# A change to a kernel

A Trainium2 kernel in Tile. Each change is traced through the code before it is run; then its result is given, and at the end why.

## The inputs

From the reference program:

~~~python
D_MODEL = 1024
BATCH = 1
SEQ = 512
DEPTH = 2
GRID_W = 64
CTX_LEN = 256
N_MIXERS = 2
BLK = 128
WINDOW = 128
ROPE_BASE = 10000.0
EPS = 1e-6
NEG_INF = -1e30
A_HEADS = 16
A_KV_HEADS = 4
A_GROUP = A_HEADS // A_KV_HEADS
A_HEAD_DIM = 64
A_WIDTH = A_HEADS * A_HEAD_DIM
A_KV_WIDTH = A_KV_HEADS * A_HEAD_DIM
A_IN = A_WIDTH + 2 * A_KV_WIDTH + A_WIDTH
B_HEADS = 16
B_NOPE = 64
B_ROPE = 32
B_V = 64
B_Q_RANK = 256
B_KV_RANK = 128
B_WIDTH = B_HEADS * B_V
B_IN = B_Q_RANK + B_KV_RANK + B_ROPE + B_WIDTH
DEPTH_2 = 1
NA_W = D_MODEL // 2
NA_HEAD_DIM = 64
NA_HEADS = NA_W // NA_HEAD_DIM
NA_KH = 8
NA_KW = 16
ML_W = D_MODEL // 2
ML_HEADS = 4
ML_HEAD_DIM = ML_W // ML_HEADS
MIX_W = NA_W + ML_W
ML_CHUNK = 64
CONV_W = 5
IN_SPLITS = (NA_W,) * 4 + (ML_W,) * 5 + (ML_HEADS,) * 4
IN_W = 4 * NA_W + 5 * ML_W + 4 * ML_HEADS
_drawn_inputs = setup_inputs
def setup_inputs(seed=0):
    out = dict(first_inputs(seed))
    for name, value in second_inputs(seed + 1).items():
        if name != "x":
            out[name + "_2"] = value
    return out
def setup_inputs(seed=0):
    import zlib
    import numpy as np
    out = dict(_drawn_inputs(seed))
    spreads = {}
    factors = {'norm_g_0': 8.0,
     'ada_b_0': 3.476,
     'a_sinks_0': 8.0,
     'norm_g_1': 8.0,
     'ada_b_1': 4.908,
     'b_q_norm_1': 8.0,
     'b_kv_norm_1': 8.0,
     'final_g': 2.801,
     'b_ada_2': 4.155,
     'norm_w_2': 2.695,
     'conv_b_2': 58.921,
     'rpb_2': 8.0,
     'ml_norm_w_2': 3.666}
    for name, (base, spread) in spreads.items():
        noise = np.random.default_rng([zlib.crc32(name.encode()), seed]).standard_normal(out[name].shape)
        drawn = base * np.exp(spread * noise) if base else spread * noise
        out[name] = __import__('jax').numpy.asarray(drawn.astype(out[name].dtype))
    for name, factor in factors.items():
        out[name] = (out[name] * factor).astype(out[name].dtype)
    return out
~~~

## The kernel

This version passes the check below. Parts that the changes do not touch are left out, as marked.

~~~python
from collections import deque
from contextlib import ExitStack
from itertools import chain, islice
import numpy as np
import concourse.bass as bass
import concourse.tile as tile
from concourse import mybir
from concourse._compat import with_exitstack
F32 = mybir.dt.float32
F32R = mybir.dt.float32r
I32 = mybir.dt.int32
AF = mybir.ActivationFunctionType
ALU = mybir.AluOpType
AX = mybir.AxisListType
PSUM = bass.MemoryType.PSUM
DRAM = bass.MemoryType.DRAM
P = 128
D = 1024
T = 512
C = 256
TC = T + C
KT = D // P
EPS = 1e-6
NEG = -1e30
MAGIC = float(0x5F3759DF)
URGENT = 300
NWL = 4
YB = (6, 5, 6, 4)
ADA0 = (1, 1, 1, 0, 1, 1, 1, 6)
WOP = 600
ADA1 = (0, 2, 2, 2, 1, 2, 2, 1)
U1 = (0, 0, 0, 1, 1, 1, 1, 0)
BH = ((4, 0), (0, 1), (2.6, 10.4))
AH = ((2, 2, 0, 0, 0, 0), (0, 0, 0, 2, 1, 1))
V_G0, V_B0, V_G1, V_B1, V_G2, V_B2, V_C, V_CC, V_C2 = 0, 8, 32, 40, 64, 72, 96, 104, 112
NV1 = 120
U_BIN, U_CB, U_CW, U_ML, U_QN, U_KN = 0, 36, 44, 84, 88, 90
NV2 = 91
def fv(ap):
    return ap.bitcast(F32)
@with_exitstack
def hybrid_dit_kernel(ctx: ExitStack, tc: tile.TileContext, A: dict, out: bass.AP):
    nc = tc.nc
    V, S, G, PE = nc.vector, nc.scalar, nc.gpsimd, nc.tensor
    cp = ctx.enter_context(tc.tile_pool(name="cp", bufs=1))
    sb = ctx.enter_context(tc.tile_pool(name="sb", bufs=2))
    ps = ctx.enter_context(tc.tile_pool(name="ps", bufs=2, space=PSUM))
    dr = ctx.enter_context(tc.tile_pool(name="dr", bufs=1, space=DRAM))
    yb = [YB[0]]
    spaces, home = {}, {}
    def open_space(name, tags, side="left"):
        st = ExitStack()
        pool = st.enter_context(tc.tile_pool(name=name, bufs=2, side=side, reuse_waits="tile"))
        spaces[name] = (st, [tag for tag, n, bufs in tags])
        for tag, n, bufs in tags:
            assert tag not in home, tag
            home[tag] = pool
            pool.tile([P, n], F32, tag=tag, name=f"{name}_{tag}", bufs=bufs)
    def close_space(*names):
        for name in names:
            st, tags = spaces.pop(name)
            st.close()
            for tag in tags:
                del home[tag]
    n_ = [0]
    def t_(shape, dt, tag, bufs=None, pool=sb):
        n_[0] += 1
        return pool.tile(list(shape), dt, tag=tag, name=f"{tag}_{n_[0]}", bufs=bufs)
    def w_(shape, dt, tag, bufs=None):
        return t_(shape, dt, tag, bufs, home[tag])
    scores = {}
    def open_scores(single):
        if scores:
            scores.pop("st").close()
        scores["st"] = st = ExitStack()
        scores["pool"] = st.enter_context(tc.tile_pool(name=f"ps{single}", bufs=2, space=PSUM))
    def spt():
        return t_([P, 1024], F32, "s", 2, scores["pool"])
    def sp1():
        return t_([P, 512], F32, "s1", 4, scores["pool"])
    def tpt(shape=(P, 512)):
        return t_(shape, F32, "t", 2, ps)
    def opt(shape=(P, 512)):
        return t_(shape, F32, "o", 1, ps)
    wide = [2, 0]
    def acc(shape=(P, 512)):
        wide[1] += 1
        ring = ("a", "ao", "asos", "at")[wide[0]]
        turn = ring[wide[1] % len(ring)]
        if turn == "t":
            return tpt(shape)
        if turn == "s":
            return spt()[:, 0:shape[1]]
        return opt(shape) if turn == "o" else t_(shape, F32, "acc", 1, ps)
    def dram(shape, name):
        return dr.tile(list(shape), F32, tag=name, name=name)
    open_scores(0)
    ident = t_([P, P], F32, "ident", 1, cp)
    nc.sync.dma_start(out=ident, in_=A["ident"])
    v1 = t_([P, NV1], F32, "v1", 1, cp)
    v2 = t_([P, NV2], F32, "v2", 1, cp)
    open_space("start", (("vst", P, 2), ("sc", 24, 1), ("x", D, 6), ("adar", D, 8), ("xT", KT * TC, 1), ("y", 512, YB[0])))
    for src, dst, n in (("vec1", v1, NV1), ("vec2", v2, NV2)):
        st = w_([n, P], F32, "vst", 2)
        nc.scalar.dma_start(out=st, in_=A[src])
        pt = tpt((P, P))
        PE.transpose(out=pt[:, 0:n], in_=st, identity=ident[0:n, 0:n])
        V.tensor_copy(out=dst, in_=pt[:, 0:n])
    sel = t_([P, 2 + 2 * P], F32, "sel", 1, cp)
    nc.scalar.dma_start(out=sel, in_=A["sel"])
    sinkb = t_([P, 16], F32, "sinkb", 1, cp)
    nc.scalar.dma_start(out=sinkb, in_=A["sinks"].partition_broadcast(P))
    nsink = t_([P, 16], F32, "nsink", 1, cp)
    sc = w_([P, 24], F32, "sc", 1)
    S.activation(out=sc, in_=v1[:, V_C:V_C + 24], func=AF.Tanh, scale=0.5)
    V.scalar_tensor_tensor(out=sc, in0=sc, scalar=1.0, in1=v1[:, V_C:V_C + 24], op0=ALU.add, op1=ALU.mult)
    cst = t_([P, KT, 16, 2], F32, "cst", 1, cp)
    cst2 = t_([P, KT, 32], F32, "cst2", 1, cp)
    for r in range(2):
        V.tensor_scalar(out=cst[:, :, :, r],
                        in0=sc[:, 8 * r:8 * r + 8].unsqueeze(2).to_broadcast([P, KT, 16]),
                        scalar1=0.5, scalar2=None, op0=ALU.mult)
    V.tensor_scalar(out=cst2, in0=sc[:, 16:24].unsqueeze(2).to_broadcast([P, KT, 32]),
                    scalar1=0.5, scalar2=None, op0=ALU.mult)
# ... lines 125 to 136 left out
        V.tensor_scalar(out=nv, in0=v, scalar1=-0.5, scalar2=None, op0=ALU.mult)
        j = t_([P, n], I32, f"nw_j{n}", 2)
        V.tensor_scalar(out=j, in0=v.bitcast(I32), scalar1=-0.5, scalar2=MAGIC, op0=ALU.mult, op1=ALU.add)
# ... lines 140 to 142 left out
        for _ in range(3):
# ... lines 144 to 151 left out
    def meansq(x, v):
        sq = t_([P, 2], F32, "sq", 6)
        for h in range(2):
            y = w_([P, 512], F32, "y", yb[0])
            S.activation(out=y, in_=x[:, h * 512:h * 512 + 512], func=AF.Square, scale=float(D ** -0.5),
                         accum_out=sq[:, h:h + 1])
        V.tensor_scalar(out=v, in0=sq[:, 0:1], scalar1=sq[:, 1:2], scalar2=EPS, op0=ALU.add, op1=ALU.add)
    def soon(n=URGENT):
        return tc.high_priority(offset=n)
    def copy(e, out, in_):
        if e is S:
            S.copy(out=out, in_=in_)
        else:
            e.tensor_copy(out=out, in_=in_)
    def split_into(hi, lo, src, he=V, le=G):
        copy(he, hi, src)
        le.tensor_tensor(out=lo, in0=src, in1=fv(hi), op=ALU.subtract)
    def raw_w(ap):
        n = ap.shape[1]
        r = []
        for h in range(2):
            t = t_([P, 4, n], F32, "wr", 3)
            nc.sync.dma_start(out=t, in_=ap[512 * h:512 * h + 512].rearrange("(k p) f -> p k f", p=P))
            r.append(t)
        return r
    w_hi, w_lo = [S], [V]
    def raw_c(ap):
        t = t_([P, KT, P], F32, "wr", 3)
        nc.sync.dma_start(out=t, in_=ap.rearrange("(k p) f -> p k f", p=P))
        return t
    def wsplit(src, shape):
        hi = t_(shape, F32R, "wh", 4)
        lo = t_(shape, F32R, "wl", NWL)
        split_into(hi, lo, src, w_hi[0], w_lo[0])
        return hi, lo
    def split_T(raw, late=False):
        hs = {}
        def at(k):
            i = k // 4
            if i not in hs:
                hs[i] = wsplit(raw[:, 4 * i:4 * i + 4, :], [P, 4, P])
            return hs[i][0][:, k % 4, :], hs[i][1][:, k % 4, :]
        if not late:
            at(0), at(4)
        return at
    def split_N(raw, places=None):
        n = raw[0].shape[2]
        qs = []
        for q in range(4):
            src = raw[q // 2][:, 2 * (q % 2):2 * (q % 2) + 2, :]
            if places is None:
                qs.append(wsplit(src, [P, 2, n]))
            else:
                hi, lo = [places[2 * i + q // 2][:, 2 * (q % 2):2 * (q % 2) + 2, :] for i in range(2)]
                split_into(hi, lo, src, w_hi[0], G)
                qs.append((hi, lo))
        return lambda k: (qs[k // 2][0][:, k % 2, :], qs[k // 2][1][:, k % 2, :])
    def follow(a, b):
        tc.add_manual_dep(a.ins, b.ins.name, mybir.DependencyInfo(
            mybir.DependencyClass.NoSync, mybir.DependencyReason.DATA), reason="order")
    behind, gate_mm = deque(), [None]
    def mm3(o, pairs, first=True, last=True):
        n = len(pairs)
        for i, ((ah, al), (bh, bl)) in enumerate(pairs):
            m = PE.matmul(out=o, lhsT=ah, rhs=bh, start=(first and i == 0), stop=False)
            if behind:
                follow(m, behind.popleft())
            PE.matmul(out=o, lhsT=ah, rhs=bl, start=False, stop=False)
            m = PE.matmul(out=o, lhsT=al, rhs=bh, start=False, stop=(last and i == n - 1))
        return m
    class HT:
        def __init__(self, with_ctx):
            self.lat = t_([P, 2, KT, T], F32R, "hT", 1)
            self.ctx = t_([P, 2, KT, C], F32R, "hTc", 1) if with_ctx else None
        def block(self, part, k0, n, b):
            if b < 4:
                return self.lat[:, part, k0:k0 + n, b * P:(b + 1) * P]
            return self.ctx[:, part, k0:k0 + n, (b - 4) * P:(b - 3) * P]
        def toks(self, k, t0, n):
            if t0 < T:
                return tuple(self.lat[:, i, k, t0:t0 + n] for i in range(2))
            return tuple(self.ctx[:, i, k, t0 - T:t0 - T + n] for i in range(2))
    class Fill:
        def __init__(self):
            self.jobs, self.cur, self.nxt = deque(), None, None
        def add(self, key, cost, job):
            self.jobs.append((key, cost, job))
        def _take(self):
            if not self.jobs:
                return None
            key, cost, job = self.jobs.popleft()
            next(job)
            return [key, cost, job]
# ... lines 245 to 257 left out
        def left(self, key):
            total, upto = 0.0, 0.0
            for j in [j for j in (self.cur, self.nxt) if j] + list(self.jobs):
                total += max(j[1], 0.0)
                if key is None or j[0] == key:
                    upto = total
            return upto
        def until(self, key):
            while any(key is None or j[0] == key for j in [j for j in (self.cur, self.nxt) if j] + list(self.jobs)):
                if self.step() is None:
                    break
    def weave(main, total, fill, key):
        rate = fill.left(key) / total
        owed = 0.0
        for c in main:
            owed += c * rate
            while owed > 0:
                f = fill.step()
                if f is None:
                    break
                owed -= f
        fill.until(key)
    def weave_even(main, total, fill, key):
        owed = 0.0
        for c in main:
            owed += fill.left(key) * min(c / max(total, c), 1.0)
            total -= c
            while owed > 0:
                f = fill.step()
                if f is None:
                    break
                owed -= f
        fill.until(key)
    class Ada:
        def __init__(self, l, w_ap, b_ap, stat, bcol, gcol):
            self.w, self.b, self.stat, self.bcol, self.gcol = w_ap, b_ap, stat, bcol, gcol
            self.mod = t_([P, 16, 2], F32, f"mod{l}", 1, cp)
            self.gs = t_([P, 8, 2], F32, f"gs{l}", 1, cp)
        def rows(self, raw):
            n = raw[0].shape[2]
            o = acc((P, n))
            for r in range(2):
                for j in range(4):
                    PE.matmul(out=o[32 * j:32 * j + 32, :], lhsT=self.stat[:, 4 * r + j], rhs=raw[r][:, j, :],
                              start=(r == 0), stop=(r == 1), tile_position=(0, 32 * j))
            R = t_([P, 512], F32, "adaR", 1)
            with soon():
                S.copy(out=R[:, 0:n], in_=o)
            return R
        def cols(self, raw, c0):
            n = raw[0].shape[2] // P
            R = self.rows(raw)
# ... lines 310 to 322 left out
        def cols2(self, raws, p):
# ... lines 324 to 329 left out
            R = t_([P, 512], F32, "adaR", 1)
# ... lines 331 to 345 left out
        def job_cols(self, n):
            raw = raw_w(self.w[:, n * 256:(n + 1) * 256])
            yield 0
            self.cols(raw, n * 256)
            yield 1.5
        def open_gates(self, n_gates):
            self.gates = [t_([P, D], F32, "gate", 2) for _ in range(n_gates)]
            for gt in self.gates:
                V.tensor_copy(out=gt[0:1, 0:1], in_=self.gs[0:1, 7, 0:1])
                nc.scalar.dma_start(out=gt, in_=self.b[2048:3072].partition_broadcast(P))
        def job_gates(self, n):
            raw = raw_w(self.w[:, 2048 + n * 256:2304 + n * 256])
            yield 0
            R = self.rows(raw)
            for r, gt in enumerate(self.gates):
                pg = acc((P, 256))
                PE.matmul(out=pg, lhsT=sel[:, 2 + r * P:2 + (r + 1) * P], rhs=R[:, 0:256], start=True, stop=True)
                g = gt[:, n * 256:n * 256 + 256]
                V.tensor_tensor(out=g, in0=g, in1=pg, op=ALU.add)
            yield 1.5
# ... lines 366 to 383 left out
    def proj_T(w, ht, t0, n, st=None):
        if st is not None:
            return st[:, t0:t0 + n]
        o = acc((P, n))
        gate_mm[0] = mm3(o, [(w(k), ht.toks(k, t0, n)) for k in range(KT)])
        return o
    def proj_N(w, ht, b, n):
        o = acc((P, n))
        mm3(o, [(ht.toks(k, b * P, P), w(k)) for k in range(KT)])
        return o
    def do_rope(x, tab, mask, r0, r1):
        sh = w_([P, T], F32, "sh", 1)
        V.stream_shuffle(out=sh[r0:r1], in_=x, mask=mask)
        G.tensor_tensor(out=sh[r0:r1], in0=sh[r0:r1], in1=tab[r0:r1, 1], op=ALU.mult)
        V.tensor_tensor(out=x, in0=x, in1=tab[r0:r1, 0], op=ALU.mult)
        V.tensor_tensor(out=x, in0=x, in1=sh[r0:r1], op=ALU.add)
    M16 = [i ^ 16 for i in range(32)]
    M8 = [i ^ 8 for i in range(32)]
    SEGS = [(0, T), (T, C)]
# ... lines 403 to 405 left out
        sg = w_([P, sum(n for _, n in segs)], F32, "sg", bufs)
# ... lines 407 to 419 left out
    def x4(i, shape, dt):
        return t_(shape, dt, f"x4{i}", 1)
    def job_wo(store, w_ap, k0):
        if k0 == 2:
            store.clear()
            store["w"] = [None] * 4
        raw = []
        for k in range(k0, k0 + 2):
            raw.append(t_([P, D], F32, "wr", 3))
            nc.sync.dma_start(out=raw[-1], in_=w_ap[k * P:(k + 1) * P, :])
        for i, r in enumerate(raw):
            if k0 == 0:
                store["w"][i] = [wsplit(r[:, h * 512:h * 512 + 512], [P, 512]) for h in range(2)]
            else:
                hi, lo = x4(2 * i, [P, D], F32R), x4(2 * i + 1, [P, D], F32R)
                store["w"][k0 + i] = [(hi[:, h * 512:h * 512 + 512], lo[:, h * 512:h * 512 + 512]) for h in range(2)]
                for h in range(2):
                    split_into(*store["w"][k0 + i][h], r[:, h * 512:h * 512 + 512], S, V if i else G)
        yield 0
    def load_rest(store, w_ap):
        store["raw"] = []
        with soon(WOP):
            for k in range(4, KT):
                for h in range(2):
                    store["raw"].append(w_([P, 512], F32, "wol", 9))
                    nc.sync.dma_start(out=store["raw"][-1], in_=w_ap[k * P:(k + 1) * P, h * 512:h * 512 + 512])
    def split_rest(store, ks):
        with soon(WOP):
            for k in ks:
                store["w"].append([])
                for h in range(2):
                    hi, lo = w_([P, 512], F32R, f"woh{k}", 2), w_([P, 512], F32R, "wol", 9)
                    split_into(hi, lo, store["raw"].pop(0), V if k == 4 else S, G if k == 7 else V)
                    store["w"][k].append((hi, lo))
    def out_proj(w_ap, store, O, nb, gate_of, x_src, done, post, early, between=lambda b: None, final=False,
# ... lines 455 to 458 left out
        w = store["w"]
        def mm(b, c0, o, ks):
            n = o.shape[1]
            for k in ks:
                h, at = divmod(c0, 512)
                mm3(o, [(O.toks(k, b * P, P), [x[:, at:at + n] for x in w[k][h]])], k == 0, k == KT - 1)
# ... lines 465 to 479 left out
        def banks(b):
            if final and b == 2:
                return [(0, opt()), (512, t_([P, 512], F32, "acc", 1, ps))]
            if final and b == 3:
                return [(0, spt()[:, 0:512]), (512, opt()[:, 0:256]), (768, t_([P, 512], F32, "acc", 1, ps)[:, 0:256])]
            o = spt()
            return [(0, o[:, 0:512]), (512, o[:, 512:1024])]
# ... lines 487 to 518 left out
    def put_o(o_dram, O, c, t0, src):
        n = src.shape[1]
        if O is not None:
            split_into(*O.toks(c, t0, n), src, S, G)
        else:
            nc.sync.dma_start(out=o_dram[c * P:(c + 1) * P, t0:t0 + n], in_=src)
    def get_o(o_dram, O, c, stage):
        n = o_dram.shape[1]
        r = stage(n)
        nc.sync.dma_start(out=r, in_=o_dram[c * P:(c + 1) * P, :])
        for t, t0, n in ((O.lat, 0, T), (O.ctx, T, C)):
            if t is not None:
                split_into(t[:, 0, c, :], t[:, 1, c, :], r[:, t0:t0 + n], S, G if c % 2 else V)
    WO = (*((f"woh{k}", 512, 2) for k in range(4, KT)), ("wol", 512, 9))
    x1_d = dram((T, D), "x1_d")
    x2_d = dram((T, D), "x2_d")
    fill = Fill()
    w0 = A["a_w_in_0"]
    KK, VV = {}, []
    un0 = [{} for _ in range(8)]
    def parts_T(w, store):
        st = store["st"] = spt()
        for k in range(0, KT, 2):
            for t0, n in SEGS:
                mm3(st[:, t0:t0 + n], [(w(k + i), ht.toks(k + i, t0, n)) for i in range(2)], k == 0, k + 2 == KT)
            if k == 2:
                w(4)
            if k + 2 < KT:
                yield 0
# ... lines 548 to 584 left out
    X = []
# ... lines 586 to 619 left out
    wide[0] = 1
# ... lines 621 to 644 left out
    O = None
    def open_o(o_dram, stage, n=7):
        nonlocal O
        O = HT(o_dram.shape[1] > T)
        for c in range(n):
            get_o(o_dram, O, c, stage)
    def job_v0():
        wv = split_N(raw_w(w0[:, 1280:1536]))
        yield 0
        for b in range(6):
            o = proj_N(wv, ht, b, 256).rearrange("p (h d) -> p h d", h=4)
            vv = w_([P, 4, 64], F32, "v", 6)
            with soon():
                S.copy(out=vv, in_=o)
            VV.append(vv)
            yield 2.6
    NORM0 = [dict(V=V,G=G,S=S)[x_] for x_ in 'VG']
    CP0 = [dict(V=V,G=G,S=S)[x_] for x_ in 'SV']
    def attend0(c):
        kv = c // 2
        q, kk = un0[c]["q"], KK[kv]
        for bp in range(3):
            op = opt((P, 256))
            pp, keys = [], []
            for bi in range(2):
# ... lines 670 to 684 left out
                for e in range(2):
# ... lines 686 to 692 left out
                    V.tensor_tensor_reduce(out=pt[:, 0:nk], in0=s_[:, c0:c0 + nk], in1=mask0[:, m0:m0 + nk],
                                           scale=-1.0, scalar=nsink[:, h:h + 1], op0=ALU.add, op1=ALU.min,
                                           accum_out=nm[:, e:e + 1])
                    S.activation(out=pt[:, 0:nk], in_=pt[:, 0:nk], func=AF.Exp, scale=-1.0,
# ... lines 697 to 707 left out
            for i, kb in enumerate(order):
# ... lines 709 to 716 left out
                ph = w_([P, 512], F32, "pth", 4)
                copy(CP0[i % len(CP0)], ph[:, 0:2 * n], tt[:, 0:2 * n])
                vt = VV[kb][:, kv]
                for e in range(2):
# ... lines 721 to 732 left out
    def gate0(c):
        while pending and pending[0][0] <= c:
            c_, bp, og = pending.popleft()
            G.tensor_tensor(out=og, in0=og, in1=un0[c_]["sg"][:, bp * 256:bp * 256 + 256], op=ALU.mult)
            put_o(o0_d, O, c_, bp * 256, og)
            if c < 7:
                break
    def normalise(p_, r, n, e):
        if e is G:
            G.tensor_tensor(out=p_, in0=p_, in1=r.to_broadcast([P, n]), op=ALU.mult)
        elif e is S:
            S.mul(out=p_, in_=p_, mul=r)
        else:
            V.tensor_scalar(out=p_, in0=p_, scalar1=r, scalar2=None, op0=ALU.mult)
    def resume(job):
        yield 0
        yield from job
    fill.add("k0", 3.9, resume(first[0]))
    fill.add("q", 3.9, resume(first[1]))
    fill.until("q")
    w_hi[0], w_lo[0] = V, G
    wide[0] = 2
    fill.add("v", 15.6, job_v0())
    wo = {}
    def add_u0(c):
        fill.add(("u", c), 7.8, job_gate_T(un0[c], w0[:, 1536 + P * c:1664 + P * c], ht, SEGS, bufs=3))
    ada_jobs = deque([("a", 1.5, ada1.job_cols(n)) for n in range(8)] + [("g", 1.5, ada0.job_gates(n)) for n in range(4)])
    for c in range(8):
        if c < 7:
# ... lines 762 to 771 left out
        for _ in range(ADA0[c]):
            fill.add(*ada_jobs.popleft())
        fill.add(("end", c), 0, iter([0]))
    fill.until("v")
    wide[0] = 0
    for c in range(8):
        if c == 7:
            open_o(o0_d, lambda n: w_([P, n], F32, "qf", 2), 6)
        weave(attend0(c), 15.6, fill, ("end", c))
    wide[0] = 1
    close_space("at0")
    open_space("lr", (("cq0", 2 * T, 1), ("cq1", 2 * T, 1), ("ckv0", TC, 1), ("ckv1", TC, 1), ("krf", TC, 1)))
# ... lines 784 to 790 left out
    def wide_w(w_ap, n):
        raw, hl = [], []
        for k in range(KT):
            raw.append(w_([P, n], F32, "wal", 9))
            nc.sync.dma_start(out=raw[k], in_=w_ap[k * P:(k + 1) * P, :])
        for k in range(KT):
            hl.append((w_([P, n], F32R, "wah", 8), w_([P, n], F32R, "wal", 9)))
            split_into(*hl[k], raw[k], S, G)
        return lambda k, a=0: (hl[k][0][:, a:], hl[k][1][:, a:])
    wa = []
    def x_src0(b):
        return A["x"][b * P:(b + 1) * P] if b < 4 else A["ctx"][(b - 4) * P:(b - 3) * P]
    def done0(b, xt, v):
        if b < 4:
            nc.scalar.dma_start(out=x1_d[b * P:(b + 1) * P, :], in_=xt)
        norm_T(xt, rsqrt(v[:, 0:1], 1), O, b, ada1, 0 if b < 4 else 1)
    def scale_split(hi, lo, src, col):
        S.mul(out=hi, in_=src, mul=col)
        V.scalar_tensor_tensor(out=lo, in0=src, scalar=col, in1=fv(hi), op0=ALU.mult, op1=ALU.subtract)
    def ranks(b, amid=None):
        a0 = 0 if b < 4 else 256
        n = 416 - a0
        kv = 256 - a0
        o = acc((P, n))
        own = mm3(o, [(O.toks(k, b * P, P), wa[0](k, a0)) for k in range(KT)])
        sq = t_([P, 2], F32, "sqr", 4)
        xn = w_([P, 416], F32, "xn", 1)
        if b < 4:
            S.activation(out=xn[:, 0:256], in_=o[:, 0:256], func=AF.Square, scale=1 / 16.0, accum_out=sq[:, 1:2])
        S.activation(out=xn[:, kv:kv + P], in_=o[:, kv:kv + P], func=AF.Square, scale=float(P ** -0.5),
                     accum_out=sq[:, 0:1])
        m = 2 if b < 4 else 1
        V.tensor_scalar(out=sq[:, 0:m], in0=sq[:, 0:m], scalar1=EPS, scalar2=None, op0=ALU.add)
# ... lines 824 to 826 left out
        V.tensor_scalar(out=xn[:, kv:kv + P], in0=o[:, kv:kv + P], scalar1=rs[:, 0:1], scalar2=None, op0=ALU.mult)
        S.copy(out=xn[:, kv + P:n], in_=o[:, kv + P:n])
        if amid:
            behind.append(own)
            amid()
        pt = tpt()
        for k in range(kv // P + 1):
            tr = PE.transpose(out=pt[:, k * P:(k + 1) * P], in_=xn[:, k * P:(k + 1) * P], identity=ident)
            if amid:
                follow(tr, gate_mm[0])
        PE.transpose(out=pt[0:32, 384:512], in_=xn[:, kv + P:n], identity=ident)
        ts = slice(b * P, (b + 1) * P)
        for k in range(kv // P):
            scale_split(cqT[0][:, k, ts], cqT[1][:, k, ts], pt[:, k * P:(k + 1) * P], qng[:, k:k + 1])
        scale_split(ckvT[0][:, ts], ckvT[1][:, ts], pt[:, kv:kv + P], v2[:, U_KN:U_KN + 1])
        S.copy(out=krf[64:96, ts], in_=pt[0:32, 384:512])
    def last_ranks(b):
        with tc.high_priority(offset=URGENT if b == 5 else 0):
            ranks(b, (lambda: next(ahead[4])) if b == 5 else None)
    grp = {}
    un1 = [{} for _ in range(8)]
    def job_group1(g):
        rq = t_([P, 2, 384], F32, "wr", 3)
        nc.sync.dma_start(out=rq, in_=A["b_w_uq_1"][:, 384 * g:384 * g + 384].rearrange("(k p) f -> p k f", p=P))
        rk = t_([P, 512], F32, "wr", 3)
        nc.sync.dma_start(out=rk, in_=A["b_w_ukv_1"][:, 512 * g:512 * g + 512])
        yield 0
        rq4 = rq.rearrange("p k (h x) -> p k h x", x=96)
        wq = x4(0, [P, 2, 2, 256], F32R)
        wq = [wq[:, i] for i in range(2)]
        split_into(wq[0].rearrange("p k (h x) -> p k h x", x=64), wq[1].rearrange("p k (h x) -> p k h x", x=64),
                   rq4[:, :, :, 0:64])
        wr_ = [t_([P, 2, P], F32R, t, n) for t, n in (("wh", 4), ("wl", NWL))]
        split_into(wr_[0].rearrange("p k (h x) -> p k h x", x=32), wr_[1].rearrange("p k (h x) -> p k h x", x=32),
                   rq4[:, :, :, 64:96])
        wk = [w_([P, 2, 4, 64], F32R, t, 1) for t in ("wkh", "wkl")]
        split_into(wk[0], wk[1], rk.rearrange("p (h t x) -> p t h x", t=2, x=64))
        wkf = [x.rearrange("p t h x -> p t (h x)") for x in wk]
        o = acc()
        mm3(o, [((wr_[0][:, k], wr_[1][:, k]), (cqT[0][:, k], cqT[1][:, k])) for k in range(2)])
        qrf = x4(3, [P, T], F32)
        with soon():
            S.copy(out=qrf, in_=o)
        do_rope(qrf, rope1, M8, 0, P)
        qr = x4(1, [P, 2, T], F32R)
        split_into(qr[:, 0], qr[:, 1], qrf)
        yield 1.3
        vv = w_([P, 6, 256], F32, "v", 2)
        grp[g] = (wq, wkf, qr, vv)
        for b0 in range(0, 6, 2):
            o = acc()
            for b in range(b0, b0 + 2):
                mm3(o[:, (b - b0) * 256:(b - b0 + 1) * 256],
                    [((ckvT[0][:, b * P:(b + 1) * P], ckvT[1][:, b * P:(b + 1) * P]), (wkf[0][:, 1], wkf[1][:, 1]))])
            with soon():
                S.copy(out=vv[:, b0:b0 + 2, :], in_=o.rearrange("p (b f) -> p b f", b=2))
            yield 0.65
    def job_pair1(c):
        yield 0
        g, p2 = divmod(c, 2)
        wq, wkf, qr, vg = grp[g]
        cs = slice(p2 * P, (p2 + 1) * P)
        ks, qs = [], []
        for e in range(2):
            ks.append(KT1[(2 * c + e) % 4])
            q = Q1[0:97, :, (2 * c + e) % 4]
            hq = 2 * p2 + e
            nc.sync.dma_start(out=fv(q[64:96]), in_=fv(qr[32 * hq:32 * hq + 32]))
            qs.append(q)
        o = acc()
        mm3(o, [((wq[0][:, k, cs], wq[1][:, k, cs]), (cqT[0][:, k], cqT[1][:, k])) for k in range(2)])
        with soon():
            for e in range(2):
                S.copy(out=qs[e][0:64, 0, :], in_=o[64 * e:64 * e + 64])
            for e in range(2):
                V.tensor_tensor(out=qs[e][0:64, 1, :], in0=o[64 * e:64 * e + 64], in1=fv(qs[e][0:64, 0, :]),
                                op=ALU.subtract)
        yield 1.3
        for t0, n in SEGS:
            o = acc((P, n))
            mm3(o, [((wkf[0][:, 0, cs], wkf[1][:, 0, cs]), (ckvT[0][:, t0:t0 + n], ckvT[1][:, t0:t0 + n]))])
            kt = [[ks[e][0:64, i, t0:t0 + n] for i in range(2)] for e in range(2)]
            with soon():
                for e in range(2):
                    S.copy(out=kt[e][0], in_=o[64 * e:64 * e + 64])
                for e in range(2):
                    V.tensor_tensor(out=kt[e][1], in0=o[64 * e:64 * e + 64], in1=fv(kt[e][0]), op=ALU.subtract)
            yield 1.0
        un1[c].update(q=qs, k=ks, v=vg[:, :, cs])
    def maxima1(c, marks=None):
        nl = t_([P, 3, 8], F32, "nm8", 2)
        for e in range(2):
            q, k = [u[0:96, 0] for u in (un1[c]["q"][e], un1[c]["k"][e])]
            for b in range(4):
                at = 4 * e + b
                s_ = sp1()
                m = PE.matmul(out=s_, lhsT=q[:, b * P:(b + 1) * P], rhs=k[:, 0:T], start=True, stop=True)
                if marks is not None:
                    marks.append(m)
                V.tensor_reduce(out=nl[:, 0, at:at + 1], in_=s_, axis=AX.X, op=ALU.max, negate=True)
                yield 0.25
                if b % 2:
                    s_ = sp1()
                    for i in range(2):
                        m = PE.matmul(out=s_[:, i * C:(i + 1) * C], lhsT=q[:, (b - 1 + i) * P:(b + i) * P],
                                      rhs=k[:, T:TC], start=True, stop=True)
                    if marks is not None:
                        marks.append(m)
                    V.tensor_reduce(out=nl[:, 1, at - 1:at + 1], in_=s_.rearrange("p (b k) -> p b k", b=2), axis=AX.X,
                                    op=ALU.max, negate=True)
                    yield 0.25
        V.tensor_tensor(out=nl[:, 2], in0=nl[:, 0], in1=nl[:, 1], op=ALU.min)
        yield 0.0
        nt = tpt((P, P))
        PE.transpose(out=nt[0:8, :], in_=nl[:, 2], identity=ident)
        nr = w_([8, 2, P], F32R, "nr", 1)
        split_into(nr[:, 0], nr[:, 1], nt[0:8, :], S, V)
        rows = Q1.rearrange("p i s (b t) -> p i (s b) t", t=P)[96:97, :, 8 * (c % 2):8 * (c % 2) + 8]
        for i in range(2):
            nc.scalar.dma_start(out=fv(rows[:, i]), in_=fv(nr[:, i]))
        yield 0.1
    rope1 = None
    ahead = [job_gate_T(un1[c], w1[:, 416 + P * c:544 + P * c], O, SEGS[:1], bufs=4) for c in range(4)]
    ahead[1:1] = [job_group1(0), job_pair1(0)]
    def between0(b):
        nonlocal rope1
        if b == 4:
            w_hi[0] = S
            open_space("pair1", (("sh", T, 1), ("zb", T, 1), ("sg", T, 4), ("wkh", 512, 1), ("wkl", 512, 1),
                                 ("v", 1536, 2), ("og", T, 1)), "right")
            rope1 = x4(2, [P, 2, T], F32)
            nc.scalar.dma_start(out=rope1, in_=A["ropeB"])
            for j, n in zip(ahead, AH[0]):
                for _ in range(n):
                    next(j)
            do_rope(krf[64:96, 0:T], rope1, M8, 64, 96)
        if b == 5:
            for j, n in zip(ahead, AH[1]):
                for _ in range(n):
                    next(j)
    out_proj(A["a_w_o_0"], wo, O, 6, lambda b: ada0.gates[0 if b < 4 else 1], x_src0, done0, last_ranks,
             lambda: wa.append(wide_w(w1[:, 0:416], 416)), between0)
    ht = O
    close_space("wo0")
    open_space("at1", (("p", 2 * T, 4), ("ac", 2 * T, 1), ("nr", 2 * P, 1), ("kt", 2 * TC, 4)))
    ada1.open_gates(1)
    KT1 = [w_([97, 2, TC], F32R, "kt", 4) for _ in range(4)]
    for i in range(2):
        G.memset(fv(KT1[0][96:97, i, :]), 1.0 - i)
    for t0, n in SEGS:
        ts = slice(t0, t0 + n)
        split_into(KT1[0][64:96, 0, ts], KT1[0][64:96, 1, ts], krf[64:96, ts], S, G)
        for i in (1, 2, 3):
            nc.sync.dma_start(out=fv(KT1[i][64:97, :, ts]), in_=fv(KT1[0][64:97, :, ts]))
    Q1 = t_([P, 2, 4, T], F32R, "hTc", 1)
    def attend1(c):
        u = un1[c]
        vv = u["v"]
        og = w_([P, T], F32, "og", 1)
# ... lines 986 to 989 left out
        def values(kb):
            for e in range(2):
                with tc.high_priority(offset=URGENT * e):
                    m = PE.matmul(out=op[64 * e:64 * e + 64, :], lhsT=vv[:, kb, 64 * e:64 * e + 64],
                                  rhs=pts[kb][:, e * T:(e + 1) * T], start=(kb == 0), stop=(kb == 5),
                                  tile_position=(0, 64 * e))
                if e == 0:
                    tc.add_manual_dep(m.ins, exps[kb].ins.name, mybir.DependencyInfo(
                        mybir.DependencyClass.Sync, mybir.DependencyReason.DATA), reason="both heads")
        for kb in range(6):
            pt = w_([P, 2 * T], F32, "p", 4)
            for e in range(2):
                Q, K = u["q"][e], u["k"][e]
# ... lines 1003 to 1010 left out
            yield 1.4
            if kb == 1 and c < 7:
                fill.until(("pair", c + 1))
                ahead = maxima1(c + 1)
            if kb:
                values(kb - 1)
                yield 0.85
            yield from islice(ahead, 4 if kb == 4 else 3)
        yield from ahead
        values(5)
        yield 0.85
        S.mul(out=og, in_=op, mul=0.5)
        dn = tpt()
        for e in range(2):
            PE.matmul(out=dn[64 * e:64 * e + 64, :], lhsT=ones64, rhs=sm[:, e * T:(e + 1) * T], start=True, stop=True,
                      tile_position=(0, 64 * e))
        for q0 in (0, C):
            V.reciprocal(out=dn[:, q0:q0 + C], in_=dn[:, q0:q0 + C])
        V.tensor_tensor(out=og, in0=og, in1=dn, op=ALU.mult)
        if c == 7 and U1[7]:
            fill.until(("u", 7))
            open_o(o1_d, lambda n: t_([P, n], F32, "wr", 3))
        G.tensor_tensor(out=og, in0=og, in1=u["sg"], op=ALU.mult)
        put_o(o1_d, O, c, 0, og)
    def add_u1(c):
        fill.add(("u", c), 5.2, job_gate_T(un1[c], w1[:, 416 + P * c:544 + P * c], ht, SEGS[:1], bufs=4))
    ada_jobs = deque([("a", 1.5, ada2.job_cols(n)) for n in range(8)] + [("g", 1.5, ada1.job_gates(n)) for n in range(4)])
    us = iter(range(4, 8))
    for i, key in ((0, "u"), (3, "u"), (4, "u"), (1, "grp"), (2, "pair")):
        fill.add(key, 2.0, resume(ahead[i]))
    for c in range(8):
        if c < 7:
            fill.add(("pair", c + 1), 3.3, job_pair1(c + 1))
        for _ in range(U1[c]):
            add_u1(next(us))
        if c == 6 + U1[7]:
            fill.add("wo", 0, job_wo(wo, A["b_w_o_1"], 2))
            fill.add("wo", 0, job_wo(wo, A["b_w_o_1"], 0))
        for _ in range(ADA1[c]):
            fill.add(*ada_jobs.popleft())
        if c % 2 == 0 and c < 6:
            fill.add(("grp", c // 2 + 1), 3.3, job_group1(c // 2 + 1))
        fill.add(("end", c), 0, iter([0]))
    wide[0] = 2
    fill.until("pair")
    wide[0] = 3
    open_scores(1)
    marks = []
    for _ in maxima1(0, marks):
        pass
    behind.extend(marks[1:9])
    for _ in ahead[5]:
        pass
    w_hi[0] = S
    O = None
    for c in range(8):
        if c == 7 and not U1[7]:
            open_o(o1_d, lambda n: t_([P, n], F32, "wr", 3))
        weave_even(attend1(c), 17.3 if c < 7 else 14.4, fill, ("end", c))
    w_hi[0] = V
    wide[0] = 1
    open_scores(2)
    yb[0] = YB[2]
    close_space("at1", "pair1", "lr")
    open_space("wo", WO[::-1])
    open_space("wo1", (("wal", 512, 9), ("wah", 512, 8), ("hf", 512, 2), ("y", 512, YB[2]), ("fg", D, 1), ("bv", 512, 1)), "right")
    w2 = A["w_in_2"]
    bcol = lambda c: v2[:, U_BIN + c:U_BIN + c + 1]
    vnat_d = dram((T, 512), "vnat_d")
    fg = w_([P, D], F32, "fg", 1)
    nc.scalar.dma_start(out=fg, in_=A["final_g"].partition_broadcast(P))
    bv = w_([P, 512], F32, "bv", 1)
    nc.scalar.dma_start(out=bv, in_=A["b_in"][1024:1536].partition_broadcast(P))
    wv = []
    def done1(b, xt, v):
        sq = t_([P, 2], F32, "sq", 6)
        for h in range(2):
            cs = slice(h * 512, h * 512 + 512)
            V.tensor_tensor(out=xt[:, cs], in0=xt[:, cs], in1=fg[:, cs], op=ALU.mult)
            y = w_([P, 512], F32, "y", yb[0])
            S.activation(out=y, in_=xt[:, cs], func=AF.Square, scale=float(D ** -0.5), accum_out=sq[:, h:h + 1])
        vz = t_([P, 1], F32, "vz", 2)
        V.tensor_scalar(out=vz, in0=sq[:, 0:1], scalar1=sq[:, 1:2], scalar2=EPS, op0=ALU.add, op1=ALU.add)
        V.tensor_scalar(out=vz, in0=vz, scalar1=EPS, scalar2=None, op0=ALU.subtract)
        V.scalar_tensor_tensor(out=v[:, 1:2], in0=v[:, 0:1], scalar=EPS, in1=vz, op0=ALU.mult, op1=ALU.add)
# ... lines 1096 to 1101 left out
    def na_values(b):
        o = acc()
        mm3(o, [(O.toks(k, b * P, P), wv[0](k)) for k in range(KT)])
        vf = w_([P, 512], F32, "y", yb[0])
        V.tensor_tensor(out=vf, in0=o, in1=bv, op=ALU.add)
        nc.sync.dma_start(out=vnat_d[b * P:(b + 1) * P, :], in_=vf)
    SO, MV, bmoz = [], [], []
    def job_mv(half, apart=False):
# ... lines 1110 to 1115 left out
        for b in range(4):
            o = proj_N(w, ht, b, 256)
            with soon():
                V.tensor_tensor(out=MV[b][:, 2 * half:2 * half + 2, 0:P], in0=o.rearrange("p (h d) -> p h d", h=2),
                                in1=bmoz[0][:, 256 * half:256 * half + 256].rearrange("p (h d) -> p h d", h=2), op=ALU.add)
            yield 2.6
    def job_o(half):
        w = split_N(raw_w(w2[:, 3584 + 256 * half:3840 + 256 * half]))
        yield 0
        for b in range(4):
            o = proj_N(w, ht, b, 256)
            d = SO[b][:, 256 * half:256 * half + 256]
            zf = w_([P, 256], F32, "zf", 2)
            with soon():
                V.tensor_tensor(out=zf, in0=o, in1=bmoz[1][:, 256 * half:256 * half + 256], op=ALU.add)
            S.activation(out=d, in_=zf, func=AF.Tanh, scale=0.5)
            V.tensor_scalar(out=d, in0=d, scalar1=0.5, scalar2=0.5, op0=ALU.mult, op1=ALU.add)
            yield 2.6
# ... lines 1134 to 1164 left out
    def job_rows():
# ... lines 1166 to 1168 left out
        for i in range(2):
# ... lines 1170 to 1172 left out
            for q, s0 in ((0, 0), (1, 8), (2, 4), (3, 12)):
                G.tensor_copy(out=wz[:, :, 32 * q:32 * q + 4], in_=rg_[:, 4 * i:4 * i + 4, s0:s0 + 4])
            split_into(hl[0], hl[1], wz)
            wgh.append(hl)
        gb = t_([P, 1], F32, "gb", 1, cp)
# ... lines 1178 to 1181 left out
        S.activation(out=pre, in_=o, func=AF.Identity, bias=gb)
        fg_ = w_([64, T], F32, "pth", 2)
        S.copy(out=fg_, in_=pre[64:128])
        la = w_([64, T], F32, "ptl", 2)
        V.scalar_tensor_tensor(out=la, in0=fg_, scalar=-1.0, in1=fg_, op0=ALU.mult, op1=ALU.max)
        S.activation(out=la, in_=la, func=AF.Exp, scale=-1.0)
        S.activation(out=la, in_=la, func=AF.Ln, bias=1.0)
        V.scalar_tensor_tensor(out=fg_, in0=fg_, scalar=0.0, in1=la, op0=ALU.min, op1=ALU.subtract)
        ones = w_([64, T], F32, "qf", 2)
        G.memset(ones, 1.0)
# ... lines 1192 to 1195 left out
        V.tensor_tensor(out=gt_, in0=pre[0:64], in1=Bt, op=ALU.subtract)
# ... lines 1197 to 1199 left out
        V.tensor_tensor(out=Bt, in0=Bt, in1=Mt, op=ALU.add)
        S.activation(out=Bt, in_=Bt, func=AF.Exp, scale=-1.0)
        V.tensor_scalar(out=Mt, in0=Mt, scalar1=-1.0, scalar2=None, op0=ALU.mult)
# ... lines 1203 to 1213 left out
    WIN = [(0, 24), (8, 32), (24, 32), (40, 24)]
    un2 = [{} for _ in range(4)]
    VW = t_([P, 2, 8, P], F32, "hTc", 1)
    def job_nq(c):
# ... lines 1218 to 1220 left out
        qf = w_([P, T], F32, "qf", 2)
        with soon():
            S.activation(out=qf.rearrange("p (j r c) -> p r j c", j=4, r=8),
                         in_=o.rearrange("p (r j c) -> p r j c", r=8, j=4), func=AF.Identity, scale=0.125,
                         bias=qb8[:, c:c + 1])
        q = w_([P, 2, T], F32R, "q", 2)
        for e in range(2):
            a, z = 64 * e, 64 - 64 * e
            split_into(q[a:a + 64, e, :], q[z:z + 64, e, :], qf[a:a + 64], S, V)
        un2[c]["q"] = q
        yield 5.2
    def job_nk(c):
# ... lines 1233 to 1235 left out
        kf = w_([P, T], F32, "qf", 2)
        with soon():
            S.activation(out=kf, in_=o, func=AF.Identity, bias=bcol(4 + c))
        kks = []
        for e in range(2):
            kk = w_([P, 2, T], F32R, "kk", 3)
            a, z = 64 * e, 64 - 64 * e
            split_into(kk[a:a + 64, 0, :], kk[a:a + 64, 1, :], kf[a:a + 64])
            nc.sync.dma_start(out=fv(kk[z:z + 64]), in_=fv(kk[a:a + 64]))
            kks.append(kk)
        yield 5.2
        un2[c]["k"] = kks
    def attend2(c):
# ... lines 1249 to 1266 left out
        for jp in range(2):
            op = opt((P, 256))
            for ji in range(2):
# ... lines 1270 to 1277 left out
                for e in range(2):
# ... lines 1279 to 1283 left out
                    V.tensor_tensor_reduce(out=pt[:, e, 0:nk], in0=so, in1=bmj[:, e].rearrange("p r w -> p (r w)"),
                                           scale=-1.0, scalar=3e38, op0=ALU.add, op1=ALU.min,
                                           accum_out=nm[:, e:e + 1])
                    S.activation(out=pt[:, e, 0:nk], in_=pt[:, e, 0:nk], func=AF.Exp, scale=-1.0,
# ... lines 1288 to 1309 left out
        G.tensor_tensor(out=og, in0=og, in1=un2[c]["sg"], op=ALU.mult)
        put_o(o2_d, O, c, 0, og)
    MQ = [[None] * 4 for _ in range(2)]
# ... lines 1313 to 1325 left out
        S.activation(out=cv, in_=up[:, 0:T], func=AF.Identity, scale=cw(0), bias=v2[:, U_CB + f:U_CB + f + 1])
# ... lines 1327 to 1329 left out
        S.activation(out=th, in_=cv, func=AF.Tanh, scale=0.5)
        V.scalar_tensor_tensor(out=cv, in0=th, scalar=1.0, in1=cv, op0=ALU.add, op1=ALU.mult)
# ... lines 1332 to 1334 left out
        S.mul(out=hi, in_=cv, mul=sc_)
        V.scalar_tensor_tensor(out=lo, in0=cv, scalar=sc_, in1=fv(hi), op0=ALU.mult, op1=ALU.subtract)
        MQ[i][h] = (hi, lo)
        yield 5.2
    def add_conv(h):
        for i in range(2):
            fill.add(("conv", h), 5.2, job_conv(i, h))
    def add_qk(c):
        fill.add(("q", c), 5.2, job_nq(c))
        fill.add(("k", c), 5.2, job_nk(c))
# ... lines 1345 to 1348 left out
    def rows_first():
        next(rows)
        yield 0
        yield next(rows)
# ... lines 1353 to 1361 left out
    wide[0] = 2
    fill.until("rows")
    wide[0] = 0
    O = None
# ... lines 1366 to 1371 left out
    wide[0] = 1
    un3 = [{} for _ in range(4)]
    PM2 = [None] * 4
    def scores2(h):
# ... lines 1376 to 1382 left out
        PM = []
# ... lines 1384 to 1400 left out
    def head2(h):
        fill.until(("mv", h // 2))
        fill.until(("o", h // 2))
        PM = PM2[h]
# ... lines 1405 to 1432 left out
        V.tensor_scalar(out=v4, in0=ba[:, :, 1], scalar1=EPS, scalar2=None, op0=ALU.add)
# ... lines 1434 to 1442 left out
        V.scalar_tensor_tensor(out=om, in0=tt, scalar=mlw[:, h:h + 1], in1=un3[h]["sg"], op0=ALU.mult, op1=ALU.mult)
        put_o(o2_d, O, 4 + h, 0, om)
    def amid(main, n, h):
        for i, c in enumerate(main):
            if i == n:
                finish2(h)
            yield c
    def add_z(h):
        fill.add(("z", h), 5.2, job_gate_T(un3[h], w2[:, 4096 + P * h:4224 + P * h], ht, SEGS[:1],
                                          bcol(32 + h)))
# ... lines 1453 to 1476 left out
    wide[0] = 1
# ... lines 1478 to 1482 left out
    def done2(b, xt, v):
        for h in range(2):
            cs = slice(h * 512, h * 512 + 512)
            G.tensor_tensor(out=xt[:, cs], in0=xt[:, cs], in1=fg[:, cs], op=ALU.mult)
        r = rsqrt(v[:, 0:1], 1)
        for h in range(2):
            cs = slice(h * 512, h * 512 + 512)
            if h:
                V.tensor_scalar(out=xt[:, cs], in0=xt[:, cs], scalar1=r, scalar2=None, op0=ALU.mult)
            else:
                S.mul(out=xt[:, cs], in_=xt[:, cs], mul=r)
            (nc.sync if h else nc.scalar).dma_start(out=out[b * P:(b + 1) * P, cs], in_=xt[:, cs])
# ... lines 1495 to 1498 left out
def _tables():
    def axial(rot):
# ... lines 1501 to 1511 left out
        return np.stack([np.tile(cos, (reps, 1)), np.tile(sn * sgn[:, None], (reps, 1))], axis=1)
# ... lines 1513 to 1554 left out
def kernel(**inputs):
# ... lines 1556 to 1559 left out
    for name, a in _layout(inputs).items():
        arrays[f"in_{name}_dram"] = a
        aps[name] = nc.dram_tensor(f"in_{name}_dram", a.shape, mybir.dt.from_np(a.dtype), kind="ExternalInput").ap()
    out = nc.dram_tensor("out_0_dram", (1, T, D), F32, kind="ExternalOutput").ap()
# ... lines 1564 to 1568 left out
~~~

## The check

Each version is built for the chip and then run in the instruction-level simulator with its race detector on. The run must end, and the outputs must be finite and agree with the reference within bounds. A version can fail by a data race, a semaphore race, a deadlock, NaN or inf, wrong values, a read of memory that it has not written, or a refusal by the build. The simulator fills memory that was never written with NaN and refuses most reads of bytes that still belong to an earlier tile. Tile gives a tile its slot at its first write; tiles of one tag take their slots in the order in which the code first writes them, while other ready work may be reordered; a deadlock over slots is found when the kernel is built.

## Change 1, to the kernel above

~~~diff
--- before.py
+++ after.py
@@ -28,7 +28,7 @@
 YB = (6, 5, 6, 4)
 ADA0 = (1, 1, 1, 0, 1, 1, 1, 6)
 WOP = 600
-ADA1 = (0, 2, 2, 2, 1, 2, 2, 1)
+ADA1 = (2, 1, 2, 2, 1, 2, 1, 1)
 U1 = (0, 0, 0, 1, 1, 1, 1, 0)
 BH = ((4, 0), (0, 1), (2.6, 10.4))
 AH = ((2, 2, 0, 0, 0, 0), (0, 0, 0, 2, 1, 1))
@@ -85,7 +85,7 @@
     wide = [2, 0]
     def acc(shape=(P, 512)):
         wide[1] += 1
-        ring = ("a", "ao", "asos", "at")[wide[0]]
+        ring = ("a", "ao", "asos", "at", "aot")[wide[0]]
         turn = ring[wide[1] % len(ring)]
         if turn == "t":
             return tpt(shape)
@@ -897,7 +897,9 @@
         mm3(o, [((wq[0][:, k, cs], wq[1][:, k, cs]), (cqT[0][:, k], cqT[1][:, k])) for k in range(2)])
         with soon():
             for e in range(2):
-                S.copy(out=qs[e][0:64, 0, :], in_=o[64 * e:64 * e + 64])
+                q_ = S.copy(out=qs[e][0:64, 0, :], in_=o[64 * e:64 * e + 64])
+                if c == 1:
+                    follow(q_, un1[0]["last"])
             for e in range(2):
                 V.tensor_tensor(out=qs[e][0:64, 1, :], in0=o[64 * e:64 * e + 64], in1=fv(qs[e][0:64, 0, :]),
                                 op=ALU.subtract)
@@ -908,11 +910,11 @@
             kt = [[ks[e][0:64, i, t0:t0 + n] for i in range(2)] for e in range(2)]
             with soon():
                 for e in range(2):
-                    S.copy(out=kt[e][0], in_=o[64 * e:64 * e + 64])
+                    last = S.copy(out=kt[e][0], in_=o[64 * e:64 * e + 64])
                 for e in range(2):
                     V.tensor_tensor(out=kt[e][1], in0=o[64 * e:64 * e + 64], in1=fv(kt[e][0]), op=ALU.subtract)
             yield 1.0
-        un1[c].update(q=qs, k=ks, v=vg[:, :, cs])
+        un1[c].update(q=qs, k=ks, v=vg[:, :, cs], last=last)
     def maxima1(c, marks=None):
         nl = t_([P, 3, 8], F32, "nm8", 2)
         for e in range(2):
@@ -935,12 +937,14 @@
                     V.tensor_reduce(out=nl[:, 1, at - 1:at + 1], in_=s_.rearrange("p (b k) -> p b k", b=2), axis=AX.X,
                                     op=ALU.max, negate=True)
                     yield 0.25
-        V.tensor_tensor(out=nl[:, 2], in0=nl[:, 0], in1=nl[:, 1], op=ALU.min)
+        with soon():
+            V.tensor_tensor(out=nl[:, 2], in0=nl[:, 0], in1=nl[:, 1], op=ALU.min)
         yield 0.0
         nt = tpt((P, P))
         PE.transpose(out=nt[0:8, :], in_=nl[:, 2], identity=ident)
         nr = w_([8, 2, P], F32R, "nr", 1)
-        split_into(nr[:, 0], nr[:, 1], nt[0:8, :], S, V)
+        with soon():
+            split_into(nr[:, 0], nr[:, 1], nt[0:8, :], S, V)
         rows = Q1.rearrange("p i s (b t) -> p i (s b) t", t=P)[96:97, :, 8 * (c % 2):8 * (c % 2) + 8]
         for i in range(2):
             nc.scalar.dma_start(out=fv(rows[:, i]), in_=fv(nr[:, i]))
@@ -1038,6 +1042,8 @@
     us = iter(range(4, 8))
     for i, key in ((0, "u"), (3, "u"), (4, "u"), (1, "grp"), (2, "pair")):
         fill.add(key, 2.0, resume(ahead[i]))
+    for _ in range(ADA1[0]):
+        fill.add("a0", *ada_jobs.popleft()[1:])
     for c in range(8):
         if c < 7:
             fill.add(("pair", c + 1), 3.3, job_pair1(c + 1))
@@ -1046,21 +1052,27 @@
         if c == 6 + U1[7]:
             fill.add("wo", 0, job_wo(wo, A["b_w_o_1"], 2))
             fill.add("wo", 0, job_wo(wo, A["b_w_o_1"], 0))
-        for _ in range(ADA1[c]):
+        for _ in range(ADA1[c] if c else 0):
             fill.add(*ada_jobs.popleft())
         if c % 2 == 0 and c < 6:
             fill.add(("grp", c // 2 + 1), 3.3, job_group1(c // 2 + 1))
         fill.add(("end", c), 0, iter([0]))
     wide[0] = 2
+    fill.until("grp")
+    wide[0] = 4
+    open_scores(1)
     fill.until("pair")
-    wide[0] = 3
-    open_scores(1)
     marks = []
-    for _ in maxima1(0, marks):
+    first1 = maxima1(0, marks)
+    for _ in islice(first1, 13):
         pass
     behind.extend(marks[1:9])
     for _ in ahead[5]:
         pass
+    fill.until("a0")
+    for _ in first1:
+        pass
+    wide[0] = 3
     w_hi[0] = S
     O = None
     for c in range(8):
~~~

### Trace

1. The hunks in diff order.
 - `ADA1` becomes (2, 1, 2, 2, 1, 2, 1, 1): how many ada jobs go into `fill` for each c.
 - `acc` gets a fifth ring "aot": PSUM tags "acc", "o", "t".
 - `job_pair1`: the S copies into `qs[e][0:64, 0, :]` get a manual dependency when c is 1. The S copies into `kt[e][0]` are kept as `last` and stored in `un1[c]`.
 - `maxima1`: the `ALU.min` and the split into `nr` are put at URGENT priority.
 - The first `ADA1[0]` ada jobs are queued under key "a0", right after "pair"; the c loop skips c = 0.
 - Startup: `fill.until("grp")`, ring 4, `open_scores(1)`, then `until("pair")`; `maxima1(0)` is split at 13 yields around `ahead[5]` and `until("a0")`; ring 3 is set afterwards.

2. Job counts. `ada_jobs` holds 8 column jobs and 4 gate jobs, 12 in all. The new tuple sums to 2+1+2+2+1+2+1+1 = 12. Two are popped before the loop, and `range(ADA1[c] if c else 0)` pops 0 at c = 0, 1 at c = 1, and 1 at c = 7, so 10 more. The deque empties exactly. The pop with `[1:]` leaves (1.5, job), so `fill.add("a0", 1.5, job)` gets its three arguments. Cumulative counts are 2, 3, 5, 7, 8, 10, 11, 12. The four gate jobs land at c = 5 (two), 6 and 7, and each `weave_even` ends with `fill.until(key)` on ("end", c). All gates are therefore emitted before the second `out_proj`.

3. PSUM. `spt` takes tag "s", two tiles of 1024 F32, 2 banks each: 4 banks. `sp1` takes 4 of 1 bank. The `ps` pool holds t 2, o 1, acc 1: 4 banks. The total is 8 with either scores tag alone and 12 with both in one pool. Could any job call `spt` after the earlier `open_scores(1)`? Ring 2, "asos", contains "s", but `wide[0] = 4` is set before `open_scores(1)`, and "aot" has no "s". The jobs that then run are pair 0, the a0 jobs, `ahead[5]` and the first slice of pair 1. `job_pair1` and `Ada.rows` draw from `acc`. `cols` and `job_gate_T` are partly unseen, but `cols` is also run under ps1 by the c loop, and `ahead[5]` ran after `open_scores(1)` before the change too. Index `wide[1] % 3` covers all three letters. No "s" tile is asked of ps1.

4. Tiles still live when the old score pool closes. The jobs before the switch are u, u, u, grp. In `job_group1` each `o` is consumed by S.copy before its yield, and the key "grp" is distinct from the tuples ("grp", 1..3). `step` is left out; if it were to run one slice of pair 0 early, that slice still consumes its `o` before `yield 1.3`. No handle to an old "s" tile is used after the close.

5. "o" as accumulator has one buffer of one bank. `acc((P, n))` with n ≤ 512 fits. Can it deadlock against `op` in attend1? The "aot" tiles are emitted before attend1(0), and ring 3 is set before that loop. Every reader of such a tile precedes the next first write of the tag in code order, so the waits run backwards only.

6. The manual dependency. `follow(q_, un1[0]["last"])` makes pair 1's q copy come after pair 0's last kt copy, with `follow(a, b)` in the same direction as `follow(m, behind.popleft())`. Is the key written first? `un1[c].update(..., last=last)` stands after the last yield, so it needs pair 0's generator to be exhausted. `until("pair")` steps while any of cur, nxt or jobs has key "pair", and `maxima1(0)` reads `un1[0]["q"]` from the same `update`. Pair 1 is queued behind pair 0 and both a0 jobs, and its prefetch stops at the opening `yield 0`. So "last" exists.

7. Does that edge need a semaphore, or close a cycle? Both ends are S copies, hence one engine; the Trainium skill's PSUM page calls the ScalarE queue strict FIFO. NoSync therefore only fixes queue order, and no data depends on it: `qs` for c = 1 are slots 2 and 3 of Q1, `kt` for c = 0 are KT1[0] and KT1[1]. `last` waits on pair 0's matmul over SEGS[1], whose acc slot was freed by earlier tiles, and nothing in pair 0 waits on pair 1. The edge points backwards in code order. `last` is bound in the e loop to the e = 1 copy of the last segment.

8. The 13 yields. For each e: b = 0 gives 1, b = 1 gives 2, b = 2 gives 1, b = 3 gives 2, so 6; twice that is 12. The 13th is `yield 0.0`, after the min. The generator stops there with nl[:, 2] written, and the `with soon()` block is closed before the yield, so no priority leaks into other jobs. Marks: 4 + 2 per e, 12 in all, so `marks[1:9]` has 8 entries. `ahead[5]` goes through mm3 in `proj_T` over 8 k values, popping one each (`job_gate_T` itself is left out). The a0 jobs use PE.matmul directly in `rows` and pop nothing.

9. The postponed tail. Transpose, `nr` split and two DMAs to row 96 of Q1 slots 0 and 1 are emitted by `for _ in first1` before `attend1(0)`, which reads that row. `nl` has 2 buffers and no other `maxima1` starts in between. Could pair 1, if begun, touch those rows? It writes rows 0:96 of slots 2 and 3. The row is written before its first reader.

10. Tag "wr", 3 buffers. `ahead[5]` was advanced once in between0(5), and if its load is there it holds one. The first a0 job takes 2, prefetched beside pair 0; the second's 2 come after. Is there a cycle in which `ahead[5]` waits on a0? Its matmuls wait on `marks`, which wait on q and k from pair 0 and on `s1` slots freed by V.tensor_reduce. None wait on a later "wr" tile, so the later loads simply wait. `adaR` with one buffer serialises the two a0 jobs in code order. At c = 7 there is one ada job, as there was.

11. Urgent priority in `maxima1`. `nr` has one buffer; a later split has to wait for the previous row DMAs, which come before it in code and need nothing from it. The operands are unchanged: S copy PSUM to SBUF, V subtract with a single PSUM input `nt`. `ada2` columns moved earlier read `cst2` through `stat` and the weights, none of which is made in this phase.

12. Weighing. No fault stands. The riskiest new access is the read `un1[0]["last"]`, closed by `fill.until("pair")` and the queue position of pair 1; next is the earlier pool switch, closed by ring "aot" having no "s". What remains open is the unseen `step` and `job_gate_T`. The forecast is that the version passes.

Verdict before the run: it passes the check (chance of passing: 88 in 100).

### Result

The version passed the check. It also gave the right result on a Trainium2 chip.

## Why change 1 passed

A near version deadlocked:

~~~text
DeadlockException: Deadlock detected!
Tile v_1304_6078 (needed by I-6086, InstTensorCopy from kernel.py::882) is waiting for a slot of tag 'v' of pool 'pair1' (bufs=2); all of that tag's slots are held by v_1221_5676, v_1268_5905.
Tile acc_1314_6126 (needed by I-6127, InstMatmult from kernel.py::216) is waiting for a slot of tag 'acc' of pool 'ps' (bufs=1); all of that tag's slots are held by acc_1306_6087.
Tile o_1315_6134 (needed by I-6135, InstMatmult from kernel.py::216) is waiting for a slot of tag 'o' of pool 'ps' (bufs=1); all of that tag's slots are held by o_1307_6095.
[cut]
~~~

From that version to this one:

~~~diff
--- before.py
+++ after.py
@@ -1044,5 +1044,5 @@
         fill.add(key, 2.0, resume(ahead[i]))
     for _ in range(ADA1[0]):
-        fill.add(*ada_jobs.popleft())
+        fill.add("a0", *ada_jobs.popleft()[1:])
     for c in range(8):
         if c < 7:
@@ -1070,5 +1070,5 @@
     for _ in ahead[5]:
         pass
-    fill.until("a")
+    fill.until("a0")
     for _ in first1:
         pass
~~~

The weak place is how far the startup drain reaches. `until` steps while any job in `cur`, `nxt` or `jobs` carries the key. With `fill.add("a0", *ada_jobs.popleft()[1:])` and `fill.until("a0")`, only the two startup jobs carry it, so the drain stops at the head of the queue.

The near version kept key "a", which all eight column jobs share. With the new `ADA1` the counts are 2, 3, 5, 7, 8, so the last "a" job is queued at c = 4. `fill.until("a")` then emits everything ahead of it, including group jobs 1 and 2, before any `attend1`. Each group writes a `v` tile from `w_([P, 6, 256], F32, "v", 2)`. Groups 0 and 1 hold both slots, and their readers, `values` in `attend1`, come later in the code.

The message shows this: v_1304 waits for a slot while v_1221 and v_1268 hold both. Likely these are groups 2, 0 and 1, since the message gives no group numbers. The tiles acc_1306 and o_1307, which hold the "acc" and "o" slots, are likely that group's matmul outputs, whose copies cannot run.

The code's key test and the two `v` buffers decide the case; the message confirms it.

The trace in hindsight. The forecast was right, but the trace passed over the place that breaks most easily. Step 2 saw key "a0" and checked only that `fill.add` gets three arguments; step 3 listed the jobs that then run, but no step tied that list to the key of `fill.until("a0")`, or counted the `v` tiles live then. Step 12 ranked `un1[0]["last"]` and the pool switch riskiest; both were soundly closed.

Recounted: 12 jobs, 13 yields, 12 marks with 8 in the slice, 8 PSUM banks; all hold. 

Steps 3 and 8 lean on the unseen parts of `cols` and `job_gate_T`; steps 4, 6 and 10 lean on `step`. The pass settles the doubts left open there for the simulator, and the separate chip run gave the right result.

To carry over. When a change adds a drain by key to a job queue, list every job that carries the key and everything queued ahead of the last one, then count the tiles those jobs hold whose readers are emitted only after the drain.
